# A change to a kernel

A Trainium2 kernel in Tile. Each change is traced through the code before it is run; then its result is given, and at the end why.

## The inputs

From the reference program:

~~~python
D_MODEL = 1024
BATCH = 1
SEQ = 256
DEPTH = 1
DEC_BATCH = 1
DEC_SEQ = 2048
PAST_LEN = 512
GRID_W = 64
N_HEADS = 4
HEAD_DIM = 64
V_DIM = 2 * HEAD_DIM
ATTN_WIDTH = N_HEADS * V_DIM
QK_WIDTH = N_HEADS * 2 * HEAD_DIM
N_FOUR_GROUPS = 4
FOUR_GROUP = 128
FOUR_WIDTH = N_FOUR_GROUPS * FOUR_GROUP
PROJ_WIDTH = 2 * QK_WIDTH + ATTN_WIDTH + FOUR_WIDTH
MIX_WIDTH = ATTN_WIDTH + FOUR_WIDTH
D_FF = 4 * D_MODEL
ROPE_BASE = 10000.0
ROPE_AXIS_DIM = HEAD_DIM // 2
Q_BLOCK = 128
EPS = 1e-6
kernel_name = "hybrid_diffattn_fnet_prefix_dit_step"
_drawn_inputs = setup_inputs
def setup_inputs(seed: int = 0) -> dict:
    key = jax.random.key(seed)
    ks = jax.random.split(key, 24)
    f32 = jnp.float32
    nrm = lambda k, shape, s: (jax.random.normal(k, shape, f32) * s)
    return {
        'x_prompt': nrm(ks[0], (BATCH, SEQ, D_MODEL), 1.0),
        'x_sample': nrm(ks[1], (DEC_BATCH, DEC_SEQ, D_MODEL), 1.0),
        'c': nrm(ks[2], (DEC_BATCH, D_MODEL), 1.0),
        'cache_k': nrm(ks[3], (DEC_BATCH, DEPTH, PAST_LEN, N_HEADS, 2, HEAD_DIM), 1.0),
        'cache_v': nrm(ks[4], (DEC_BATCH, DEPTH, PAST_LEN, N_HEADS, V_DIM), 1.0),
        'c_ctx': nrm(ks[5], (D_MODEL,), 1.0),
        'w_mod': nrm(ks[6], (DEPTH, D_MODEL, 6 * D_MODEL), 0.5 * D_MODEL ** -0.5),
        'b_mod': nrm(ks[7], (DEPTH, 6 * D_MODEL), 0.02),
        'norm1_g': 1.0 + nrm(ks[8], (DEPTH, D_MODEL), 0.02),
        'w_in': nrm(ks[9], (DEPTH, D_MODEL, PROJ_WIDTH), D_MODEL ** -0.5),
        'q_norm_g': 1.0 + nrm(ks[10], (DEPTH, HEAD_DIM), 0.02),
        'k_norm_g': 1.0 + nrm(ks[11], (DEPTH, HEAD_DIM), 0.02),
        'lambda_q1': nrm(ks[12], (DEPTH, HEAD_DIM), 0.1),
        'lambda_k1': nrm(ks[13], (DEPTH, HEAD_DIM), 0.1),
        'lambda_q2': nrm(ks[14], (DEPTH, HEAD_DIM), 0.1),
        'lambda_k2': nrm(ks[15], (DEPTH, HEAD_DIM), 0.1),
        'subln_g': 1.0 + nrm(ks[16], (DEPTH, V_DIM), 0.02),
        'w_four': nrm(ks[17], (DEPTH, N_FOUR_GROUPS, FOUR_GROUP, FOUR_GROUP), FOUR_GROUP ** -0.5),
        'w_out': nrm(ks[18], (DEPTH, MIX_WIDTH, D_MODEL), MIX_WIDTH ** -0.5),
        'norm2_g': 1.0 + nrm(ks[19], (DEPTH, D_MODEL), 0.02),
        'w1': nrm(ks[20], (DEPTH, D_MODEL, D_FF), D_MODEL ** -0.5),
        'w2': nrm(ks[21], (DEPTH, D_FF, D_MODEL), D_FF ** -0.5),
    }
def setup_inputs(seed=0):
    import zlib
    import numpy as np
    out = dict(_drawn_inputs(seed))
    spreads = {}
    factors = {'cache_k': 4.783,
     'cache_v': 4.024,
     'norm1_g': 3.117,
     'q_norm_g': 8.0,
     'k_norm_g': 2.759,
     'lambda_q1': 8.0,
     'lambda_k1': 3.667,
     'lambda_q2': 64.0,
     'lambda_k2': 8.0,
     'subln_g': 23.943,
     'norm2_g': 6.17}
    for name, (base, spread) in spreads.items():
        noise = np.random.default_rng([zlib.crc32(name.encode()), seed]).standard_normal(out[name].shape)
        drawn = base * np.exp(spread * noise) if base else spread * noise
        out[name] = __import__('jax').numpy.asarray(drawn.astype(out[name].dtype))
    for name, factor in factors.items():
        out[name] = (out[name] * factor).astype(out[name].dtype)
    return out
~~~

## The kernel

This version passes the check below. Parts that the changes do not touch are left out, as marked.

~~~python
import math
from contextlib import ExitStack
import numpy as np
import concourse.bass as bass
import concourse.tile as tile
from concourse import mybir
from concourse.masks import make_identity
F32 = mybir.dt.float32
F32R = mybir.dt.float32r
AF = mybir.ActivationFunctionType
ALU = mybir.AluOpType
AX = mybir.AxisListType
PSUM = bass.MemoryType.PSUM
DRAM = bass.MemoryType.DRAM
P = 128
D = 1024
KD = D // P
# ... lines 18 to 22 left out
DFF = 4096
# ... lines 24 to 26 left out
TSTEP, AVS = 5.2, 6
FULL = (4, 14)
PSCALE = 512 / math.sqrt(256 * 128)
def f32(ap):
    return ap.bitcast(F32)
def body(tc, a, out):
    nc = tc.nc
    ctx = ExitStack()
    with ctx:
# ... lines 36 to 55 left out
        ident = cst("ident", [P, P])
# ... lines 57 to 61 left out
        modc = cst("modc", [P, 48, 2])
        scale1 = cst("scale1", [P, KD, 2])
        scale2 = cst("scale2", [P, KD, 2])
# ... lines 65 to 146 left out
        def mk_gate(pps, dst, c0, s, halves=(0, 1)):
            for hf in halves:
                pg = pps.tile([P, 512], F32, tag="pg", name=f"pg{c0}_{s}_{hf}", bufs=1)
                for j in range(4):
                    col = modc[:, c0 + hf * 4 + j, s:s + 1]
                    nc.tensor.matmul(pg[:, j * P:(j + 1) * P], col.to_broadcast([P, P]), ident, start=True, stop=True)
                nc.scalar.copy(dst[:, hf * 512:hf * 512 + 512], pg)
        def norm(pool, xt, nm, dst=None):
            junk = pool.tile([P, D], mybir.dt.bfloat16, tag="nsq", name=f"nsq{nm}", bufs=1)
# ... lines 156 to 158 left out
            rs = pool.tile([P, 1], F32, tag="nrs", name=f"nrs{nm}")
            pow_mhalf(rs, ss, 1)
            nc.vector.tensor_scalar_mul(xt if dst is None else dst, xt, rs)
        def mod_T(pool, pps, xn, scale, shift0, s, nm, bufs=1):
            hT = pool.tile([P, KD, P], F32, tag="hT", name=f"hT{nm}", bufs=bufs)
            for b in range(2):
                pt = pps.tile([P, 4, P], F32, tag="pt", name=f"pt{nm}_{b}")
# ... lines 166 to 168 left out
                for j in range(4):
                    k = b * 4 + j
                    nc.scalar.activation(hT[:, k, :], pt[:, j, :], AF.Identity,
                                         bias=modc[:, shift0 + k, s:s + 1], scale=scale[:, k, s:s + 1])
            return hT
        right = ExitStack()
        with ExitStack() as c1:
            p1 = c1.enter_context(tc.tile_pool(name="p1", bufs=2))
            wp = c1.enter_context(tc.tile_pool(name="p1w", bufs=1))
            pp = c1.enter_context(tc.tile_pool(name="p1p", bufs=2, space=PSUM))
            pps = c1.enter_context(tc.tile_pool(name="p0p", bufs=1, space=PSUM))
# ... lines 180 to 182 left out
            def t2r(nm):
                return po.tile([P, 512], F32R, tag="t2r", name=nm, bufs=6)
            X, HH, PJ, RS, QK = {}, {}, {}, {}, {}
# ... lines 186 to 203 left out
            def squares(i, m, single=False):
                if m == 0:
                    RS[i] = (p1.tile([P, 16], F32, tag="qss", name=f"qss{i}"), p1.tile([P, 16], F32, tag="qrs", name=f"qrs{i}"))
                ss, rs = RS[i]
                sq = t2(f"sq{i}_{m}")
                nc.scalar.activation(sq, PJ[i, m], AF.Square)
                nc.vector.tensor_reduce(ss[:, m * 8:m * 8 + 8], sq.rearrange("p (g d) -> p g d", d=64), axis=AX.X, op=ALU.add)
                c = slice(m * 8, m * 8 + 8) if single else slice(0, 16)
                if m == 1 or single:
                    nc.vector.tensor_scalar(ss[:, c], ss[:, c], 1.0 / 64, EPS, op0=ALU.mult, op1=ALU.add)
                    nc.gpsimd.tensor_tensor(rs[:, c], ss[:, c], mhalf[:, c], op=ALU.pow)
# ... lines 215 to 219 left out
            def qk_post(i, ms=(0, 1), dst=None):
# ... lines 221 to 224 left out
                rs = RS[i][1]
# ... lines 226 to 254 left out
            def head_T(src, nm):
                pt = pp.tile([P, 4, P], F32, tag="pt", name=f"pt{nm}")
# ... lines 257 to 259 left out
                ptf = pt.rearrange("p h t -> p (h t)")
# ... lines 261 to 344 left out
            with tc.manual_schedule():
                with tc.tile_pool(name="p0r", bufs=3) as rows, tc.tile_pool(name="p0m", bufs=KD - 3, side="right") as more:
# ... lines 347 to 356 left out
                    pt0 = [pp.tile([P, 4, P], F32, tag="pt", name=f"pta0_{b}") for b in range(2)]
# ... lines 358 to 375 left out
                with tc.tile_pool(name="p0h", bufs=6, reuse_waits="tile") as halves:
# ... lines 377 to 414 left out
                    pt1 = [pp.tile([P, 4, P], F32, tag="pt", name=f"pta1_{b}") for b in range(2)]
# ... lines 416 to 438 left out
                po = c1.enter_context(tc.tile_pool(name="p1o", bufs=2, reuse_waits="tile"))
# ... lines 440 to 449 left out
            wm, LAST = None, N1 - 1
# ... lines 451 to 557 left out
        with ExitStack() as c2:
            yp = c2.enter_context(tc.tile_pool(name="f_y", bufs=1, side="right", reuse_waits="tile"))
            ft = c2.enter_context(tc.tile_pool(name="f_t", bufs=2, reuse_waits="tile"))
            fw = c2.enter_context(tc.tile_pool(name="f_w", bufs=1, reuse_waits="tile"))
            pp = c2.enter_context(tc.tile_pool(name="f_p", bufs=2, space=PSUM, reuse_waits="tile"))
# ... lines 563 to 573 left out
            def pab(nm):
                return pp.tile([P, 512], F32, tag="ab", name=f"pab{nm}", bufs=5)
# ... lines 576 to 617 left out
            def even_odd(n, t):
                d, T = DD[n], n // P // 2
                ps = pp.tile([P, 512], F32, tag="y", name=f"rev{n}_{t}", bufs=3)
                nc.tensor.matmul(ps, jm, d[2 * T - 1 - t], start=True, stop=False)
                nc.tensor.matmul(ps, kn if t == 0 else k0, d[(2 * T - t) % (2 * T)], start=False, stop=True)
# ... lines 623 to 625 left out
                if t == 0:
                    V.tensor_copy(o[0:1, :], d[T][0:1, :])
# ... lines 628 to 633 left out
            def prep(n):
                for _ in range(min(n, len(PREP))):
                    fn, *args = PREP.pop(0)
                    fn(*args)
            def head_T2(m, pt):
                for h in range(H):
                    nc.tensor.transpose(pt[:, h * P:h * P + P], qko[m][:, h * P:h * P + P], ident)
                return [f32(x).rearrange("p (h t) -> p h t", h=H) for x in split(pt, f"qkT{LAST}_{m}")]
            with tc.manual_schedule():
                ptq = [pp.tile([P, 512], F32, tag="y", name=f"pt{LAST}_{m}", bufs=3) for m in range(2)]
# ... lines 644 to 646 left out
                jm, k0, kn = (fw.tile([P, P], F32, tag=x, name=x) for x in ("jm", "k0", "kn"))
                for t in (jm, k0, kn):
                    nc.gpsimd.memset(t, 0.0)
                nc.gpsimd.tensor_copy(jm[:, 1:P], ident[:, P - 1:0:-1])
                nc.gpsimd.tensor_copy(k0[:, 0:1], ident[:, 0:1])
                nc.gpsimd.tensor_scalar(kn[:, 0:1], ident[:, 0:1], -1.0, 0.0, op0=ALU.mult, op1=ALU.add)
# ... lines 653 to 667 left out
                A = [None] * 4
# ... lines 669 to 682 left out
                for nm in ("c256", "s256", "c1024", "s1024", "c512", "s512"):
                    MT[nm] = [dft(m, nm, t) for t, m in enumerate(mats[nm])]
# ... lines 685 to 690 left out
                for g in range(4):
                    B = ab(g, 1, [O[t] for t in range(4)], so, 512, "o")
# ... lines 693 to 702 left out
                for n, (ea, ma, eb, mb), w, p in (
# ... lines 704 to 707 left out
                    for g in range(4):
# ... lines 709 to 714 left out
                        if n == "e" and g == 0:
                            q_store(LAST, parts[1])
# ... lines 717 to 722 left out
        with ExitStack() as c3_:
            aks = [kv_even.enter_context(tc.tile_pool(name="a_ke", bufs=1, side="right", reuse_waits="tile")),
                   c3_.enter_context(tc.tile_pool(name="a_ko", bufs=1, side="right", reuse_waits="tile"))]
# ... lines 726 to 728 left out
            pS = c3_.enter_context(tc.tile_pool(name="a_ps", bufs=1, space=PSUM, reuse_waits="tile"))
# ... lines 730 to 756 left out
            class Group:
                def __init__(self, hd, g):
                    self.hd, self.g, self.nm = hd, g, f"{hd.nm}_{g}"
                    self.S, self.mx, self.sm, self.p0, self.p1, self.tot = {}, {}, {}, {}, {}, {}
                    self.pt, self.A = {}, {}
                    self.po = None
# ... lines 763 to 770 left out
                def bank(self, nm, tag):
                    if self.edge is not None:
                        self.edge += 1
                        tag = "pt" if self.edge % 7 > 4 else "S"
# ... lines 775 to 777 left out
                def fill(self, j, m, b):
# ... lines 779 to 784 left out
                    S = self.bank(f"S{self.nm}_{j}_{m}_{b}", "S")
# ... lines 786 to 793 left out
                def exp(self, j, m, b):
# ... lines 795 to 807 left out
                    nc.scalar.activation(dst, S, AF.Exp, bias=self.mx[j][:, m, 6:7], accum_out=self.sm[j][:, m, b:b + 1])
# ... lines 809 to 830 left out
                def tr(self, kb):
                    if not kb:
                        self.edge = -1 if self.last else None
                    pt = self.bank(f"pt{self.nm}_{kb}", "pt")
                    for t in range(2):
                        for j in range(2):
                            c = (t * 2 + j) * P
                            nc.tensor.transpose(pt[:, c:c + P], self.p0[j][:, (kb + t) * P:(kb + t + 1) * P], ident)
                    self.pt[kb] = pt
                def ah(self, kb):
                    full = kb in self.hd.vf
                    t = at.tile([P, 512], F32 if full else F32R, tag="af" if full else "ah", name=f"ah{self.nm}_{kb}", bufs=2 if full else 4)
                    nc.scalar.copy(t, self.pt[kb])
                    self.A[kb] = [t]
                def al(self, kb):
                    t = at.tile([P, 512], F32R, tag="al", name=f"al{self.nm}_{kb}", bufs=4)
                    nc.vector.tensor_sub(t, self.pt[kb], f32(self.A[kb][0]))
                    self.A[kb].append(t)
                def mul(self, kb):
                    if self.po is None:
                        self.po = pS.tile([P, 512], F32, tag="po", name=f"po{self.nm}")
                    A = self.A.pop(kb)
                    for t in range(2):
# ... lines 854 to 857 left out
                        if len(A) == 1:
                            nc.tensor.matmul(self.po[:, 0:256], self.hd.vf[kb][:, t, :], A[0][:, c], start=first, stop=last)
                        else:
                            mm3(self.po[:, 0:256], self.hd.V[:, kb + t, 0, :], self.hd.V[:, kb + t, 1, :], A[0][:, c], A[1][:, c], first, last)
                def o1(self):
                    self.oT = at.tile([P, 256], F32, tag="oT", name=f"oT{self.nm}")
                    nc.scalar.copy(self.oT, self.po[:, 0:256])
                def o2(self):
                    for j in range(2):
                        nc.tensor.transpose(self.po[:, 256 + j * P:256 + j * P + P], self.oT[:, j * P:j * P + P], ident)
                def o3(self):
                    self.o = at.tile([P, 256], F32, tag="o", name=f"o{self.nm}")
                    nc.vector.tensor_copy(self.o, self.po[:, 256:512])
                def o4(self):
                    osq = at.tile([P, P], F32, tag="osq", name=f"osq{self.nm}", bufs=1)
                    self.oss = at.tile([P, 4], F32, tag="oss", name=f"oss{self.nm}")
                    for j in range(2):
                        nc.scalar.activation(osq, self.o[:, j * P:j * P + P], AF.Square, accum_out=self.oss[:, j:j + 1])
# ... lines 876 to 883 left out
            class Prompt(Group):
# ... lines 885 to 887 left out
                def scores(self, j):
                    self.S[j] = self.bank(f"S{self.nm}_{j}", "pt")
# ... lines 890 to 896 left out
                def exp(self, j):
# ... lines 898 to 900 left out
                    for m, d in enumerate((self.p0[j], self.p1[j])):
                        nc.scalar.activation(d, S[:, m * 256:m * 256 + 256], AF.Exp, bias=self.tl[j][:, m:m + 1],
                                             accum_out=self.tl[j][:, 2 + m:3 + m])
# ... lines 904 to 910 left out
                def ah(self):
                    t = at.tile([P, 512], F32R, tag="ahp", name=f"ah{self.nm}", bufs=1)
                    nc.scalar.copy(t, self.pt[0])
                    self.A[0] = [t]
                def al(self):
                    t = at.tile([P, 512], F32R, tag="alp", name=f"al{self.nm}", bufs=1)
                    nc.vector.tensor_sub(t, self.pt[0], f32(self.A[0][0]))
                    self.A[0].append(t)
                def mul(self):
                    self.po = self.bank(f"po{self.nm}", "pt")
                    super().mul(0)
                def o2(self):
                    self.po = self.bank(f"oo{self.nm}", "pt")
                    super().o2()
            ev = []
            def add(t, fn, *args):
                ev.append((t, len(ev), fn, args))
            T = TSTEP
            u = T / 5.0
            def load_wout():
# ... lines 931 to 934 left out
                for n, k in ((0, 0), (0, 1), (1, 2), (1, 3), (2, 4), (2, 5), (2, 6), (2, 7)):
                    w = f32(ts[n])[:, k % 2 * D:k % 2 * D + D] if n < 2 else f32(ts[n])[:, (k - 4) * D:(k - 3) * D]
                    nc.sync.dma_start(w, wv[:, k, :])
                    WOUT.append(w)
            for h in range(H):
                hd, hp = Head(0, h), Head(1, h)
                base = h * 32 * T
                add(base - 18 * T + 0.7 if h else -3.04 * T, hd.load_k)
                add(base - 14 * T + 0.7 if h else 0.9 * T, hd.load_v)
                add(base - 13 * T + 0.7 if h else 0.91 * T, hp.load_k)
                add(base - 13 * T + 0.71 if h else 0.92 * T, hp.load_v)
                gp, r = Prompt(hp, 0), base + 10 * T
                add(r - 2 * T, gp.qload)
                for j in range(2):
                    for t, fn in ((5.25, gp.scores), (5.85, gp.rowmax), (6.33, gp.exp), (8.0, gp.combine)):
                        add(r + t * u, fn, j)
                    r += 2 * T
                for t, fn, *args in ((5.25, gp.tr, 0), (6.33, gp.ah), (6.95, gp.al), (15.25, gp.mul), (16.33, gp.o1),
                                     (25.25, gp.o2), (25.9, gp.o3), (27.32, gp.o4), (28.557, gp.o5), (29.0, gp.o6)):
                    add(r + t * u, fn, *args)
                for g in range(hd.ng):
                    gr = Group(hd, g)
                    add(base - 2 * T + 0.6 * u if base else -3.03 * T, gr.qload)
                    for st in range(4):
                        j, m = divmod(st, 2)
                        t0 = base + st * T
                        for b in range(hd.nbk):
                            add(t0 - T + (0.76 + 0.66 * b) * u, gr.fill, j, m, b)
                            add(t0 - T + (1.26 + 0.66 * b) * u, gr.rowmax, j, m, b)
# ... lines 964 to 968 left out
                    for q in range(4):
                        w = base + (AVS + q) * T
# ... lines 971 to 976 left out
                        for n, kb in enumerate(order):
# ... lines 978 to 981 left out
                            add(w + T + (3.9 + 0.01 * n) * u, gr.mul, kb)
                    w = base + (AVS + 5) * T + 1.0 * u
                    for t, fn in ((0, gr.o1), (0.4, gr.o2), (0.75, gr.o3), (2.32, gr.o4), (3.557, gr.o5), (4.0, gr.o6)):
                        add(w + t * u, fn)
                    base += 4 * T
            add(base - 16 * T, load_wout)
            with tc.manual_schedule():
                for _, _, fn, args in sorted(ev, key=lambda e: (e[0], e[1])):
                    fn(*args)
        ORDER = (1, 6, 2, 7, 5, 4, 3)
        NF = DFF // P // 2
        w1s = a["w1"][0].rearrange("(k p) f -> p k f", p=P)
        RAW, HR = {}, {}
        def bf(q):
            b, f = divmod(q, NF)
            return b, (NF - 1 - f if b % 2 else f)
        def raw(nm, src):
            t = ms1.tile([P, 512], F32, tag="raw", name=nm, bufs=8)
            nc.sync.dma_start(t.rearrange("p (k f) -> p k f", f=src.shape[-1]) if len(src.shape) == 3 else t, src)
            return t
        def w_load(q):
            RAW[q] = {}
            for n in range(2):
                c0 = n * (DFF // 2) + bf(q)[1] * P
                for m in range(2):
                    nm = f"a{n + 1}{m + 1}"
                    RAW[q][nm] = raw(f"{nm}_{q}", w1s[:, 4 * m:4 * m + 4, c0:c0 + P])
        def hr_load(nm, src):
            t = ms1.tile([P, 4, 384], F32, tag="hr", name=nm, bufs=3)
            nc.sync.dma_start(t, src)
            return t
        def h_load(b, p):
            HR[b, p] = hr_load(f"hr{b}_{p}", hop[p][b])
# ... lines 1015 to 1018 left out
        def op(nm, shared=True):
# ... lines 1020 to 1029 left out
        def t_prep(n):
# ... lines 1031 to 1033 left out
            hi, lo = op(f"T{n}", n % (16 + AHEAD) < OPB)
            nc.scalar.copy(hi, src)
            nc.vector.tensor_sub(lo, src, f32(hi))
            TO[n] = hi, lo
        def s_load(m):
            i, r = divmod(m, 12)
            b, c = divmod(r, 4)
            SR[m] = hr_load(f"sr{m}", sop[PO[i]][b][:, 4 * c:4 * c + 4, :])
        def s_prep(m):
            src = SR[m // 2][:, m % 2 * 2:m % 2 * 2 + 2, :]
            pool, bufs = (ms2s, 2) if m % 3 < 2 else (own["t6"], 1)
            hi, lo = (pool.tile([P, 2, 384], F32R, tag=f"s{x}", name=f"s{x}{m}", bufs=bufs) for x in "hl")
            nc.scalar.copy(hi, src)
            nc.vector.tensor_sub(lo, src, f32(hi))
# ... lines 1048 to 1054 stand in the diff
        ITEMS.append((NQ - 1, 3))
        def wset(q):
            return q - 1 if q and q % NF == 0 else q
        WO5, HO, LO = {}, {}, []
        LEFT = {1: "a11", 2: "a12", 3: "s4", 4: "a22", 5: "s1", 6: "s2", 7: "s3"}
        def w_cast(n):
            if n < len(ITEMS):
                q, p = wset(ITEMS[n][0]), ITEMS[n][1]
                if (q, p) not in WO5:
                    WO5[q, p] = op(f"W{q}_{p}")
                    nc.scalar.copy(WO5[q, p][0], RAW[q][LEFT[p]])
                    LO.append((q, p))
        def w_low():
            for q, p in LO:
                hi, lo = WO5[q, p]
                nc.vector.tensor_sub(lo, RAW[q][LEFT[p]], f32(hi))
            LO.clear()
# ... lines 1072 to 1077 left out
        def h_prep(b, p):
            src = HR.pop((b, p))
            pool = hpa if p in (1, 6) else hp
# ... lines 1081 to 1083 left out
                nc.scalar.copy(hi[:, c, :], t)
                nc.vector.tensor_sub(lo[:, c, :], t, f32(hi[:, c, :]))
            HO[b, p] = hi, lo
        def w_ahead():
            R = RAW[0]
            for n in (1, 2):
                R[f"s{n}"] = f32(ms2s.tile([P, 2, 384], F32R, tag="sl", name=f"wsa{n}", bufs=2)).rearrange("p a b -> p (a b)")[:, 0:512]
            nc.vector.tensor_add(R["s1"], R["a21"], R["a22"])
            nc.vector.tensor_sub(R["s2"], R["s1"], R["a11"])
            nc.vector.tensor_sub(R["a21"], R["a11"], R["a21"])
            R["s3"] = R["a21"]
        def mlp_ahead(part):
            if part == 0:
                for n in range(2):
# ... lines 1098 to 1110 stand in the diff
        fss = cst("fss", [P, 4])
        with ExitStack() as c4, ExitStack() as c4x, ExitStack() as c4w:
            t4 = c4.enter_context(tc.tile_pool(name="o_t", bufs=2, reuse_waits="tile"))
            wp = c4.enter_context(tc.tile_pool(name="o_w", bufs=1, reuse_waits="tile"))
            tx = c4x.enter_context(tc.tile_pool(name="o_x", bufs=2, reuse_waits="tile"))
            wp0 = c4w.enter_context(tc.tile_pool(name="o_w0", bufs=1, reuse_waits="tile"))
            pp = c4.enter_context(tc.tile_pool(name="o_p", bufs=2, space=PSUM, reuse_waits="tile"))
            g1 = [wp.tile([P, D], F32, tag=f"g1_{s}", name=f"g1_{s}") for s in range(2)]
            WO = [[[q.tile([P, 512], F32R, tag=f"wo{x}{hf}_{k}", name=f"wo{x}{hf}_{k}") for k in range(KD)] for x in "hl"]
                  for hf, q in ((0, wp0), (1, wp))]
            M, XT, XN, HT, PS = {}, {}, {}, {}, {}
            def w_split(hf):
                c = slice(hf * 512, hf * 512 + 512)
                wh, wl = WO[hf]
                for k in range(KD):
                    nc.scalar.copy(wh[k], WOUT[k][:, c])
                    nc.vector.tensor_sub(wl[k], WOUT[k][:, c], f32(wh[k]))
            def mix_load(i):
                src = a["x_prompt"][0][i * P:i * P + P] if i < 2 else a["x_sample"][0][i * P - NP:i * P - NP + P]
                if i == LAST:
                    XT[i] = [f32(ms2s.tile([P, 2, 384], F32R, tag="sh", name=f"xo{i}_{hf}", bufs=2)).rearrange("p a b -> p (a b)")[:, 0:512]
                             for hf in range(2)]
                    for hf in range(2):
                        nc.sync.dma_start(XT[i][hf], src[:, hf * 512:hf * 512 + 512])
                else:
                    XT[i] = tx.tile([P, D], F32, tag="x", name=f"xo{i}", bufs=3)
                    nc.sync.dma_start(XT[i], src)
                am = tx.tile([P, 512], F32, tag="am", name=f"am{i}")
                nc.sync.dma_start(am, att[i])
                mT = tx.tile([P, 8, P], F32, tag="mT", name=f"mT{i}")
                nc.sync.dma_start(mT[:, 4:8, :], four[:, i * P:i * P + P].rearrange("(k p) t -> p k t", p=P))
                M[i] = am, mT
            def mix(i):
                am, mT = M[i]
                pm = pp.tile([P, 4, P], F32, tag="pm", name=f"pmx{i}", bufs=1)
                for k in range(4):
                    nc.tensor.transpose(pm[:, k, :], am[:, k * P:k * P + P], ident)
                nc.scalar.activation(mT[:, 0:4, :], pm, AF.Copy, scale=cols[:, 96:97])
                mh = t4.tile([P, KD, P], F32R, tag="mh", name=f"mh{i}")
                ml = t4.tile([P, KD, P], F32R, tag="ml", name=f"ml{i}")
                nc.vector.tensor_copy(mh, mT)
                nc.vector.tensor_sub(ml, mT, f32(mh))
# ... lines 1153 to 1163 stand in the diff
                gt = t4.tile([P, 512], F32, tag="gt", name=f"gt{i}_{hf}")
                nc.vector.tensor_mul(gt, PS.pop((i, hf)), g1[s][:, hf * 512:hf * 512 + 512])
                nc.vector.tensor_add(x_half(i, hf), x_half(i, hf), gt)
            def x_store(i):
                if i == LAST:
                    for hf in range(2):
                        nc.sync.dma_start(xnew[i][:, hf * 512:hf * 512 + 512], XT[i][hf])
                else:
                    nc.sync.dma_start(xnew[i], XT[i])
            def x_norm(i):
                XN[i] = t4.tile([P, D], F32, tag="xn", name=f"xn{i}")
                norm(t4, XT[i], f"b{i}", XN[i])
            def finish(i):
                s = 1 if i < 2 else 0
                HT[i] = mod_T(t4, pp, XN.pop(i), scale2, 24, s, f"b{i}", bufs=4)
                t = i % NTH
                b, c = t // 3, slice(t % 3 * P, t % 3 * P + P)
                if i < NTH:
                    if t == NTH - 1:
                        for p, k in ((1, 0), (2, 4)):
                            nc.sync.dma_start(hop[p][b][:, :, c], HT[i][:, k:k + 4, :])
                    return
                ha, hb = HT.pop(t), HT.pop(i)
                b11, b21, b12, b22 = ha[:, 0:4, :], ha[:, 4:8, :], hb[:, 0:4, :], hb[:, 4:8, :]
                T = [t4.tile([P, 4, P], F32, tag="ht", name=f"ht{n}_{t}", bufs=6) for n in range(4)]
                nc.gpsimd.tensor_sub(T[0], b12, b11)
                nc.gpsimd.tensor_sub(T[1], b22, T[0])
                nc.gpsimd.tensor_sub(T[2], b22, b12)
                nc.gpsimd.tensor_sub(T[3], T[1], b21)
                for p, src in ((1, b11), (6, T[1]), (2, b21), (7, T[2]), (5, T[0]), (4, T[3]), (3, b22)):
# ... lines 1194 to 1222 stand in the diff
                        c4x.close()
# ... lines 1224 to 1248 stand in the diff
            pp = c5.enter_context(tc.tile_pool(name="m_p", bufs=2, space=PSUM, reuse_waits="tile"))
            PSB, U, G = {}, {}, {}
            def w_add(q, n):
                R = RAW[q]
                x, y, f = (("a21", "a22", nc.vector.tensor_add), ("s1", "a11", nc.vector.tensor_sub),
                           ("a11", "a21", nc.vector.tensor_sub), ("a12", "s2", nc.vector.tensor_sub))[n]
                t = t5.tile([P, 512], F32, tag=f"ws{n}", name=f"ws{n}_{q}", bufs=1)
                f(t, R[x], R[y])
                R[f"s{n + 1}"] = t
            TS = {}
            def ts_load(k):
                TS[k] = ms1.tile([P, 4, 384], F32, tag="hr", name=f"ts{k}", bufs=3).rearrange("p a b -> p (a b)").rearrange("p (n c) -> p n c", n=3)
                nc.sync.dma_start(TS[k][:, 0:2, :], w2s[:, 0, k, :].rearrange("p (n c) -> p n c", n=2))
                nc.sync.dma_start(TS[k][:, 2, :], w2s[:, 1, k, 512:1024])
# ... lines 1263 to 1267 left out
            def mms(q, p):
                b = q // NF
                bank = {1: "A", 2: "A", 6: "B", 7: "B", 5: "C", 3: "C", 4: "D"}[p]
                first = p in (1, 6, 5, 4)
                if first:
                    PSB[q, bank] = pp.tile([P, 384], F32, tag=f"p{bank}", name=f"p{bank}{q}")
                ps = PSB[q, bank]
                (wh, wl), (hh, hl) = WO5[wset(q), p], HO[b, p]
# ... lines 1276 to 1282 left out
            def squares():
                for q, nm, z in SQ:
                    g = t5.tile([P, 384], F32, tag=f"g{nm}", name=f"g{nm}_{q}")
                    nc.scalar.activation(g, z, AF.Relu)
                    nc.scalar.activation(g, g, AF.Square)
                    G[q, nm] = g
                SQ.clear()
            def post(q, p, ps):
                def new(nm):
                    U[q, nm] = t5.tile([P, 384], F32, tag=f"u{nm}", name=f"u{nm}_{q}")
                    return U[q, nm]
                if p == 1:
                    nc.scalar.copy(new("s"), ps)
                elif p == 6:
                    nc.vector.tensor_add(new("2"), ps, U[q, "s"])
                elif p == 2:
                    SQ.append((q, "11", ps))
                elif p == 7:
                    nc.vector.tensor_add(new("3"), ps, U[q, "s"])
                else:
                    z = new("z")
                    if p == 4:
                        nc.vector.tensor_sub(z, U[q, "3"], ps)
                    else:
                        nc.vector.tensor_add(z, ps, U[q, "3" if p == 5 else "2"])
                    SQ.append((q, {5: "22", 4: "21", 3: "12"}[p], z))
            def g_add(q, n):
                g11, g12, g21, g22 = (G[q, x] for x in ("11", "12", "21", "22"))
                t = t5.tile([P, 384], F32, tag="gs", name=f"gs{n}_{q}", bufs=4)
                if n == 0:
                    nc.gpsimd.tensor_add(t, g12, g22)
                elif n == 1:
                    nc.gpsimd.tensor_sub(t, G[q, 0], g11)
                elif n == 2:
                    nc.gpsimd.tensor_sub(t, g11, g12)
                else:
                    nc.gpsimd.tensor_sub(t, g21, G[q, 1])
                G[q, n] = t
            def g_stores(q, n):
                b, fp = bf(q)
# ... lines 1323 to 1393 stand in the diff
                        nxt = (q % NF - NF, p)
                        if nxt in ((-3, 5), (-3, 4), (-2, 1)):
                            h_load(b + 1, {5: 1, 4: 6, 1: 2}[p])
                        if nxt in ((-2, 2), (-2, 5)):
                            h_halves(b + 1, *{2: (7, "h"), 5: (5, "l")}[p])
                        if nxt in ((-1, 1), (-1, 6)):
                            h_load(b + 1, {1: 4, 6: 3}[p])
                    if q in TSETS and p == 6:
                        ts_load(TSETS.index(q))
                    if q - 1 in TSETS and p == 1:
                        ts_sum(TSETS.index(q - 1))
                    if q - 1 in TSETS and p == 7:
                        k = TSETS.index(q - 1)
                        nc.sync.dma_start(tsum[k], TS.pop(k))
                    if q and p in (2, 7, 5, 4):
                        if p == 2:
                            squares()
# ... lines 1411 to 1415 left out
                    if q == NQ - 1 and p == 7:
# ... lines 1417 to 1420 left out
                    if q == NQ - 1 and p == 4:
# ... lines 1422 to 1425 left out
                squares()
                s_prep(1)
                g_stores(NQ - 2, 1)
                g_stores(NQ - 1, 0)
                for n in range(4):
                    g_add(NQ - 1, n)
                g_stores(NQ - 1, 1)
        with ExitStack() as c6:
            wk = own["wk"] = c6.enter_context(tc.tile_pool(name="y_w", bufs=2, reuse_waits="tile"))
            t6 = own["t6"] = c6.enter_context(tc.tile_pool(name="y_t", bufs=2, reuse_waits="tile"))
            pp = c6.enter_context(tc.tile_pool(name="y_p", bufs=2, space=PSUM, reuse_waits="tile"))
            g2 = [wk.tile([P, D], F32, tag=f"g2_{s}", name=f"g2_{s}", bufs=1) for s in range(2)]
            UU, U3, X, ST = {}, {}, {}, []
            def target(p, t):
                return {2: (t, 0), 5: (t + NTH, 1), 3: (t, 1), 4: (t + NTH, 0)}.get(p)
# ... lines 1441 to 1446 left out
            def y_post(i, b, j, ps):
# ... lines 1448 to 1466 left out
                tt, hf = target(p, t)
                s = 1 if tt < 2 else 0
                nc.vector.tensor_mul(c, c, g2[s][:, hf * 512:hf * 512 + 512])
                nc.vector.tensor_add(c, c, X[j])
                dst = out[0][0][tt * P:tt * P + P] if s else out[1][0][tt * P - NP:tt * P - NP + P]
                ST.append((dst[:, hf * 512:hf * 512 + 512], c))
# ... lines 1473 to 1477 left out
            for i in range(7):
                for k in range(16):
# ... lines 1480 to 1483 left out
                    elif k < AHEAD:
# ... lines 1485 to 1487 left out
            with tc.manual_schedule():
                pend, NM, loaded, KS = None, 7 * 24, 4, []
                for i in range(7):
                    for b in range(3):
                        ps = [pp.tile([P, 512], F32, tag="ps", name=f"ps{i}_{b}_{j}", bufs=6) for j in range(3)]
                        for k in range(16):
                            n, m = i * 16 + k, (i * 3 + b) * 8 + k // 2
                            for x in PREP.get((i, b, k), ()):
                                while loaded < 112 and loaded <= x + BLOCKS.get(PO[loaded // 16], 3):
# ... lines 1497 to 1517 left out
                            if i == 0 and b == 1 and k in (2, 6, 10, 14):
                                s, hf = divmod(k // 4, 2)
                                mk_gate(pp, g2[s], 40, s, (hf,))
# ... lines 1521 to 1537 left out
def _consts():
# ... lines 1539 to 1549 left out
    def odd(n, rows, scale):
# ... lines 1551 to 1554 left out
        return c * scale, s * scale
# ... lines 1556 to 1561 left out
    def part(v):
        b = v.astype(np.float32).view(np.uint32)
        return ((b + 0x7ff + ((b >> 12) & 1)) & np.uint32(0xfffff000)).view(np.float32)
    for n in ("2048", "1024", "512", "256"):
        for x in "cs":
            v = k[x + n]
            k[x + n] = np.stack([part(v), part(v - part(v))], 1)
# ... lines 1569 to 1572 left out
_OUTS = [(1, NP, D), (1, NS, D), (NP, 512), (NP, 512)]
def _build(nc, inputs):
# ... lines 1575 to 1581 left out
    outs = [nc.dram_tensor(f"out_{i}", s, F32, kind="ExternalOutput").ap() for i, s in enumerate(_OUTS)]
# ... lines 1583 to 1593 left out
~~~

## The check

Each version is built for the chip and then run in the instruction-level simulator with its race detector on. The run must end, and the outputs must be finite and agree with the reference within bounds. A version can fail by a data race, a semaphore race, a deadlock, NaN or inf, wrong values, a read of memory that it has not written, or a refusal by the build. The simulator fills memory that was never written with NaN and refuses most reads of bytes that still belong to an earlier tile. Tile gives a tile its slot at its first write; tiles of one tag take their slots in the order in which the code first writes them, while other ready work may be reordered; a deadlock over slots is found when the kernel is built. The race detector takes semaphore waits and drains, with what follows from them, as order. Queue order serves between TensorE's matmuls and transposes, except in the row-tile case below; on another engine it does not order a compute instruction's write after an earlier compute instruction's read, whatever the distance. It also counts as data races, when nothing orders them, two engines on one PSUM bank and 32-partition quadrant, reads included; two matmuls from different row tiles of one tiling mode into one bank and quadrant; and two Pool instructions in which different Q7 cores both read or both write the same 16 partitions, the cores being counted from each operand's start partition. A wait on an engine's compute instruction covers its earlier compute instructions. Most reads of SBUF or PSUM bytes last written under another tensor's name are refused, padding included.

## Change 1, to the kernel above

~~~diff
--- before.py
+++ after.py
@@ -1048,7 +1048,7 @@
             SO[m] = hi, lo
         LEAD = 4
         NQ = 3 * NF
-        TSETS = [b * NF + q for b, q0, w in ((0, 3, 5), (1, 1, 6), (2, 1, 5)) for q in range(q0, q0 + 2 * w, 2)]
+        TSETS = [b * NF + q for b, q0, w in ((0, 4, 5), (1, 1, 6), (2, 1, 5)) for q in range(q0, q0 + 2 * w, 2)]
         ITEMS = []
         for q in range(NQ):
             ITEMS += [(q, 1), (q, 6)] + ([(q - 1, 3)] if q else []) + [(q, 2), (q, 7), (q, 5), (q, 4)]
@@ -1098,13 +1098,16 @@
                     h_prep(0, ORDER[n])
                     w_cast(n)
                     w_low()
-                w_cast(2)
-                w_low()
-            else:
+            elif part == 1:
                 for n in range(2):
                     h_load(0, ORDER[n + 3])
+                w_cast(2)
                 w_cast(3)
+            else:
                 w_low()
+                R = RAW[0]
+                nc.vector.tensor_sub(R["a12"], R["a12"], R["s2"])
+                R["s4"] = R["a12"]
         NTH = NT // P // 2
         seq = [i + s * NTH for i in range(NTH) for s in range(2)]
         LAST = seq[-1]
@@ -1153,11 +1156,13 @@
                 M[i] = mh, ml
             def x_half(i, hf):
                 return XT[i][hf] if i == LAST else XT[i][:, hf * 512:hf * 512 + 512]
-            def out_mm(i, hf):
+            def out_mm(i, hf, k0=0, k1=KD):
                 mh, ml = M[i]
-                po = PS[i, hf] = pp.tile([P, 512], F32, tag="po", name=f"po4_{i}_{hf}", bufs=3)
+                if not k0:
+                    PS[i, hf] = pp.tile([P, 512], F32, tag="po", name=f"po4_{i}_{hf}", bufs=3)
+                po = PS[i, hf]
                 wh, wl = WO[hf]
-                for k in range(KD):
+                for k in range(k0, k1):
                     mm3(po, mh[:, k, :], ml[:, k, :], wh[k], wl[k], k == 0, k == KD - 1)
             def out_post(i, hf):
                 s = 1 if i < 2 else 0
@@ -1194,29 +1199,42 @@
                     nc.sync.dma_start(hop[p][b][:, :, c], src)
             with tc.manual_schedule():
                 N4 = len(seq)
-                mix_load(seq[0])
-                mix_load(seq[1])
+                s0, s1, s2 = seq[:3]
+                mix_load(s0)
+                mix_load(s1)
+                mix(s0)
                 w_split(0)
-                mix(seq[0])
-                out_mm(seq[0], 0)
-                mk_gate(pp, g1[1], 16, 1)
-                mix(seq[1])
+                out_mm(s0, 0, 0, 4)
+                mix(s1)
+                out_mm(s0, 0, 4)
+                mk_gate(pp, g1[1], 16, 1, (0,))
                 w_split(1)
                 kv_even.close()
                 ms1 = ctx.enter_context(tc.tile_pool(name="m_s1", bufs=2, side="right"))
                 ms2s = ctx.enter_context(tc.tile_pool(name="m_s2s", bufs=2, side="right", reuse_waits="tile"))
-                mix_load(seq[2])
-                out_mm(seq[1], 0)
-                mk_gate(pp, g1[0], 16, 0)
-                out_post(seq[0], 0)
-                out_mm(seq[0], 1)
-                out_post(seq[1], 0)
-                for n, i in enumerate(seq):
-                    if n > 1:
-                        out_mm(i, 0)
-                    if n and n + 1 < N4:
+                mix_load(s2)
+                out_mm(s1, 0)
+                mk_gate(pp, g1[0], 16, 0, (0,))
+                out_post(s0, 0)
+                out_mm(s0, 1)
+                mk_gate(pp, g1[1], 16, 1, (1,))
+                out_post(s1, 0)
+                mix(s2)
+                out_post(s0, 1)
+                x_store(s0)
+                x_norm(s0)
+                mix_load(seq[3])
+                out_mm(s1, 1)
+                mk_gate(pp, g1[0], 16, 0, (1,))
+                out_post(s1, 1)
+                x_store(s1)
+                x_norm(s1)
+                finish(s0)
+                for n, i in enumerate(seq[2:], 2):
+                    out_mm(i, 0)
+                    if n < N4 - 1:
                         mix(seq[n + 1])
-                    if 0 < n < N4 - 2:
+                    if n < N4 - 2:
                         mix_load(seq[n + 2])
                     if n == N4 - 1:
                         c4w.close()
@@ -1224,25 +1242,26 @@
                         ms2 = ctx.enter_context(tc.tile_pool(name="m_s2", bufs=2, side="right", reuse_waits="tile"))
                         c5r = ExitStack()
                         hpa = c5r.enter_context(tc.tile_pool(name="m_ha", bufs=1, side="right", reuse_waits="tile"))
+                    out_post(i, 0)
+                    if n == N4 - 1:
                         mlp_ahead(0)
-                    if n > 1:
-                        out_post(i, 0)
-                    if n:
-                        finish(seq[n - 1])
-                        out_mm(i, 1)
+                    finish(seq[n - 1])
+                    out_mm(i, 1)
                     if n == N4 - 1:
                         mlp_ahead(1)
                     out_post(i, 1)
+                    if n == N4 - 1:
+                        mlp_ahead(2)
                     x_store(i)
                     if n < N4 - 1:
                         x_norm(i)
-                    if n == N4 - 4:
+                    if n == N4 - 7:
                         w_load(0)
-                        for p in ORDER[:3]:
-                            h_load(0, p)
-                        w_load(1)
+                    if n in (N4 - 6, N4 - 5, N4 - 4):
+                        h_load(0, ORDER[n - N4 + 6])
                     if n == N4 - 3:
                         w_ahead()
+                        w_load(1)
         with c5r, ExitStack() as c5:
             hp = c5.enter_context(tc.tile_pool(name="m_h", bufs=1, reuse_waits="tile"))
             t5 = c5.enter_context(tc.tile_pool(name="m_t", bufs=2, reuse_waits="tile"))
@@ -1323,71 +1342,85 @@
                 for p, x in (((1, "11"), (4, "22"), (2, "21")) if n == 0 else ((5, 0), (6, 1), (7, 2), (3, 3))):
                     nc.sync.dma_start(sop[p][b][:, fp, :], G[q, x])
             FIN = {}
+            def flat(nm):
+                return ms1.tile([P, 4, 384], F32, tag="hr", name=nm, bufs=3).rearrange("p a b -> p (a b)")
             def fin_norm():
                 rs = fss[:, 3:4]
+                xn = FIN["x"] = flat("xnf")
                 for hf in range(2):
-                    junk = t5.tile([P, 384], F32, tag="gs", name=f"nsqf{hf}", bufs=4).bitcast(mybir.dt.bfloat16)[:, 0:512]
-                    nc.scalar.activation(junk, XT[LAST][hf], AF.Square, accum_out=fss[:, hf:hf + 1])
+                    nc.scalar.activation(xn[:, hf * 512:hf * 512 + 512], XT[LAST][hf], AF.Square, accum_out=fss[:, hf:hf + 1])
                 nc.vector.tensor_add(fss[:, 2:3], fss[:, 0:1], fss[:, 1:2])
                 nc.vector.tensor_scalar(fss[:, 2:3], fss[:, 2:3], 1.0 / D, EPS, op0=ALU.mult, op1=ALU.add)
                 pow_mhalf(rs, fss[:, 2:3], 1)
-                xn = f32(hp.tile([P, 4, 384], F32R, tag="mhh3", name="xnf")).rearrange("p a b -> p (a b)")
+            def fin_scale():
                 for hf in range(2):
-                    nc.vector.tensor_scalar_mul(xn[:, hf * 512:hf * 512 + 512], XT[LAST][hf], rs)
-                FIN["x"] = xn
-            def flat(nm):
-                return ms1.tile([P, 4, 384], F32, tag="hr", name=nm, bufs=3).rearrange("p a b -> p (a b)")
-            def fin_T():
-                h = FIN["h"] = flat("hf")[:, 0:1024].rearrange("p (k t) -> p k t", t=P)
-                for n, (bank, k0, k1) in enumerate((("C", 0, 3), ("D", 3, 6), ("D", 6, 8))):
-                    pt = pp.tile([P, 384], F32, tag=f"p{bank}", name=f"ptf{n}")
-                    for k in range(k0, k1):
-                        nc.tensor.transpose(pt[:, (k - k0) * P:(k - k0 + 1) * P], FIN["x"][:, k * P:(k + 1) * P], ident)
-                    for k in range(k0, k1):
-                        nc.scalar.activation(h[:, k, :], pt[:, (k - k0) * P:(k - k0 + 1) * P], AF.Identity,
-                                             bias=modc[:, 24 + k, 0:1], scale=scale2[:, k, 0:1])
+                    nc.vector.tensor_scalar_mul(FIN["x"][:, hf * 512:hf * 512 + 512], XT[LAST][hf], fss[:, 3:4])
+            def fin_T(n):
+                if n == 0:
+                    FIN["h"] = flat("hf")[:, 0:1024].rearrange("p (k t) -> p k t", t=P)
+                h = FIN["h"]
+                bank, k0, k1 = (("C", 0, 3), ("D", 3, 6), ("D", 6, 8))[n]
+                pt = pp.tile([P, 384], F32, tag=f"p{bank}", name=f"ptf{n}")
+                for k in range(k0, k1):
+                    nc.tensor.transpose(pt[:, (k - k0) * P:(k - k0 + 1) * P], FIN["x"][:, k * P:(k + 1) * P], ident)
+                for k in range(k0, k1):
+                    nc.scalar.activation(h[:, k, :], pt[:, (k - k0) * P:(k - k0 + 1) * P], AF.Identity,
+                                         bias=modc[:, 24 + k, 0:1], scale=scale2[:, k, 0:1])
             FC = slice(2 * P, 3 * P)
             def fin_load():
                 FIN["a"] = flat("haf")[:, 0:1024].rearrange("p (n k t) -> p n k t", n=2, t=P)
                 for n, p in enumerate((1, 2)):
                     nc.sync.dma_start(FIN["a"][:, n], hop[p][2][:, :, FC])
-            def fin_sums():
-                T = flat("tf").rearrange("p (n k t) -> p n k t", n=3, t=P)
+            def fin_sums(n):
                 b11, b21, b12, b22 = FIN["a"][:, 0], FIN["a"][:, 1], FIN["h"][:, 0:4, :], FIN["h"][:, 4:8, :]
-                nc.gpsimd.tensor_sub(T[:, 0], b12, b11)
-                nc.gpsimd.tensor_sub(T[:, 1], b22, T[:, 0])
-                nc.gpsimd.tensor_sub(b12, b22, b12)
-                nc.gpsimd.tensor_sub(T[:, 2], T[:, 1], b21)
-                FIN["t"] = ((5, T[:, 0]), (6, T[:, 1]), (7, b12), (4, T[:, 2]), (3, b22))
+                if n == 0:
+                    T = FIN["T"] = flat("tf").rearrange("p (n k t) -> p n k t", n=3, t=P)
+                    nc.vector.tensor_sub(T[:, 0], b12, b11)
+                    nc.vector.tensor_sub(T[:, 1], b22, T[:, 0])
+                else:
+                    T = FIN["T"]
+                    nc.vector.tensor_sub(b12, b22, b12)
+                    nc.vector.tensor_sub(T[:, 2], T[:, 1], b21)
+                    FIN["t"] = ((5, T[:, 0]), (6, T[:, 1]), (7, b12), (4, T[:, 2]), (3, b22))
             def fin_store():
                 for p, t in FIN["t"]:
                     nc.sync.dma_start(hop[p][2][:, :, FC], t)
-            FINISH = {1: (fin_norm,), 3: (fin_T,), 4: (fin_load,), 6: (fin_sums,), 7: (fin_store,)}
+            FINISH = {10: (fin_norm, ()), 12: (fin_scale, ()), 13: (fin_T, (0,)), 14: (fin_T, (1,)), 15: (fin_T, (2,)),
+                      16: (fin_load, ()), 19: (fin_sums, (0,)), 21: (fin_sums, (1,)), 22: (fin_store, ())}
+            def casts(n):
+                return n + LEAD + 1 if n > 6 else (4, 5, 6, 7, 8, 10, 11)[n]
+            NCAST = [4]
             with tc.manual_schedule():
-                w_cast(LEAD)
                 for n, (q, p) in enumerate(ITEMS):
                     b, last = q // NF, q % NF == NF - 1 and q // NF < 2
-                    w_low()
-                    w_cast(n + LEAD + 1)
-                    squares()
                     if n < 4:
                         h_prep(0, ORDER[n + 2])
-                        if n + 5 < 7:
+                        if n < 2:
                             h_load(0, ORDER[n + 5])
+                    w_low()
+                    while NCAST[0] < casts(n):
+                        w_cast(NCAST[0])
+                        NCAST[0] += 1
+                    squares()
                     ps = mms(q, p)
-                    for fn in FINISH.get(n, ()):
-                        fn()
+                    fn, args = FINISH.get(n, (None, ()))
+                    if fn:
+                        fn(*args)
                     if n == 5:
                         h_prep(0, 3)
+                    early = q == 0 and p == 6
+                    if early:
+                        post(q, p, ps)
                     nw = q + 1
-                    if p == 1 and wset(q) == q:
+                    if q and p == 1 and wset(q) == q:
                         w_add(q, 3)
                     if nw < NQ and wset(nw) == nw:
-                        for x in {6: (0, 1), 2: (2,)}.get(p, ()):
+                        for x in ({7: (0, 1), 5: (2,)} if q == 0 else {6: (0, 1), 2: (2,)}).get(p, ()):
                             w_add(nw, x)
                     if p == 7 and q + 2 < NQ and wset(q + 2) == q + 2:
                         w_load(q + 2)
-                    post(q, p, ps)
+                    if not early:
+                        post(q, p, ps)
                     if last:
                         h_prep(b + 1, p)
                     if b < 2:
~~~

### Trace

1. Hunks in diff order.
 - `TSETS`: the first start moves from 3 to 4. Touches `ts_load`, `ts_sum`, tag `hr` (3 bufs).
 - `mlp_ahead`: now three parts. The last writes `a12 - s2` into `a12` and names it `s4` (tag `raw`, 8 bufs).
 - `out_mm`: gains a k range (tag `po`, 3 bufs).
 - Output-phase prologue: `mix`, `mk_gate` halves, `mix_load`, `x_norm` and `finish` reordered (tags `x`, `am`, `mT`, `mh`, `po`, `pg`, `xn`).
 - Output loop: starts at n=2; `mlp_ahead` parts, `w_load` and `h_load` move.
 - `fin_*`: split up and moved to n=10..22. `xnf` moves to tag `hr`, and the sums move to the Vector engine.
 - MLP loop: the casts are governed by `casts(n)` and `NCAST`; `w_add(0,3)` is dropped; `w_add(1,0)`, `w_add(1,1)`, `w_add(1,2)` and one `post` move (tags `ws0..3`, bufs=1).

2. TSETS. NF = 4096/128/2 = 16. The sets are 4,6,8,10,12, then 17..27, then 33..41, which is 16 as before. The last of block 0 loads at (12,6) and stores at (13,7). The first `h_load(1,1)` comes at (13,5), after (13,7). `hr` order closes.

3. Prologue. `po` tiles are s0_0, s1_0, s0_1, with `out_post(s0, 0)` ahead of the third; s1_1 comes after both `out_post(s1, 0)` and `out_post(s0, 1)`. Three slots suffice. `mix(s2)` needs the `mh` slot of s0, and `out_mm(s0, 1)` precedes it. `mix_load(seq[3])` needs the `x` slot of s0, and `x_store(s0)` and `x_norm(s0)` precede it. The split `out_mm` keeps start at k==0 and stop at k==KD-1. Both `g1` halves are written before the `out_post` that reads them: `g1[1]` half 1 before `out_post(s0, 1)`, `g1[0]` half 1 before `out_post(s1, 1)`.

4. Early loads. NTH = 9 and N4 = 18. Tokens t=0..2 are finished by `finish(seq[5])` at n=6, while `h_load(0, ...)` runs at n=12,13,14. The `hop` bytes are written first. `w_load(0)` at 11 precedes `w_ahead` at 15. Closed.

5. ITEMS indices: (0,1)0 (0,6)1 (0,2)2 (0,7)3 (0,5)4 (0,4)5; (1,1)6 (1,6)7 (0,3)8 (1,2)9 (1,7)10 (1,5)11 (1,4)12; (2,1)13 (2,6)14 (1,3)15 (2,2)16 (2,7)17 (2,5)18.

6. In-place `s4`. Items 2 and 3 are cast in part 1, and `w_low()` reads `a12` before the subtraction writes it, so the values hold. Slots: `w_load(2)` at n=3 wants four `raw` slots. `a12_0` as `s4` is read by the cast of item 8, at n=5 (`casts(5)` = 10), and by `w_low` at n=6. Is that a cycle? The load sits on the sync queue, the readers on Scalar and Vector. The printed lines put no sync instruction between n=3 and n=6 that those readers need. The load might simply wait, or a strict builder order might refuse it; this stays a risk, unsettled.

7. Cast schedule. Bounds for n=0..6 are 4,5,... as the tuple gives: (4,5,6,7,8,10,11). With `NCAST = [4]` and `while NCAST[0] < casts(n)`, n=0 casts none, n=1 item 4, n=2 item 5, n=3 item 6, n=4 item 7, n=5 items 8 and 9, n=6 item 10. The tuple holds 4 at index 0 and 5 at index 1, so this list agrees. From n=7 the bound is n+5, exclusive: n=7 casts item 11, n=8 item 12, n=14 item 18. The old code called `w_cast(n + LEAD + 1)` inclusively: n=6 cast item 11, n=13 cast item 18. The steady lead is therefore one item shorter. Each item still reaches `mms` in time: item 11 is cast at 7, lowered at 8, used at 11.

8. Does the shorter lead meet a slot? Tag `ws0` has `bufs=1`. `w_add(1,0)` at n=3 (q=0, p==7) makes `ws0_1`, which is `RAW[1]["s1"]`. `LEFT[5] = "s1"`, so item 11 reads it twice: `nc.scalar.copy` in `w_cast`, and `nc.vector.tensor_sub(lo, RAW[q][LEFT[p]], f32(hi))` in `w_low`.
 - n=7: `w_low()` runs first, with item 10 in `LO`. Then item 11 is cast and appended to `LO`.
 - Still n=7, (1,6): nw=2 and p==6, so `w_add(2, 0)` runs, and its `f(t, R[x], R[y])` is the first write of `ws0_2`.
 - n=8: `w_low()` reads `ws0_1` for item 11.
 The first write of `ws0_2` needs the one slot of `ws0_1`, whose last read comes later on the same Vector queue, under `tc.manual_schedule()`. The read cannot pass the write, and the write cannot have its slot before the read.

9. Test of that against the old order: item 11 was cast at n=6 and lowered at the start of n=7, just before `w_add(2,0)`. The old code was exactly tight, and the new one misses by one. The next trip repeats it: item 18 is cast at n=14 and lowered at n=15, while `w_add(3,0)` runs at n=14. Could `ws0_2` use another slot? `name=f"ws{n}_{q}", bufs=1` says no. Could the low read another tile? `RAW[1]["s1"]` is still `ws0_1`.

10. `fin_*`. `xnf` is written at 10 and 12 and last read at 15; `hf` from 13, `haf` at 16, `tf` at 19 in the slot of `xnf`; the store at 22 precedes `ts_load` at (4,6), n=28. `pC`: C1 lives from 11 to 15, and `ptf0` at 13 has the other slot. `pD`: D1 is read at 12, and `ptf1` and `ptf2` come at 14 and 15. The Vector sums read SBUF and write SBUF, which is legal. Closed.

11. Weighing. The certain fault is the one-slot cycle on `ws0` at n=7, on every schedule, as both instructions are on one engine in fixed order. The `raw` wait of step 6 would, if it fails, also be a slot deadlock. The rest closes. The forecast is a deadlock over tile slots, found when the kernel is built.

Verdict before the run: it deadlocks (chance of passing: 4 in 100).

### Result

The version deadlocked.

~~~text
DeadlockException: Deadlock detected!
Tile ws0_2_17561 (needed by I-17562, InstTensorTensor from kernel.py::1275) is waiting for a slot of tag 'ws0' of pool 'm_t' (bufs=1); all of that tag's slots are held by ws0_1_17455.
Tile a22_3_17642 (needed by I-17643, InstDMACopy from kernel.py::1000) is waiting for a slot of tag 'raw' of pool 'm_s1' (bufs=8); all of that tag's slots are held by a11_2_17459, a11_3_17636, a12_2_17461, a12_3_17638, a21_2_17463, a21_3_17640, a22_1_17125, a22_2_17465.
If the tiles on a line above must be live at the same time, raise bufs= for their tag or give some of them another tag.
  line 1622, in kernel: with tile.TileContext(nc, schedule_with_timeline_sim=True) as tc:
~~~

## Trying a fix

Steps 8 and 9 found this fault. The message's `ws0_2` waiting on `ws0_1`, `bufs=1`, is theirs; `a22_3` waits on `a22_1`, which item 12's later cast would release. `casts` must cover item 11 at n=6, as an exclusive bound of n+6.

~~~diff
--- before.py
+++ after.py
@@ -1389,5 +1389,5 @@
                       16: (fin_load, ()), 19: (fin_sums, (0,)), 21: (fin_sums, (1,)), 22: (fin_store, ())}
             def casts(n):
-                return n + LEAD + 1 if n > 6 else (4, 5, 6, 7, 8, 10, 11)[n]
+                return n + LEAD + 2 if n > 5 else (4, 5, 6, 7, 8, 10)[n]
             NCAST = [4]
             with tc.manual_schedule():
~~~

Items 10 and 11 are cast at n=6 and lowered at the start of n=7, before `w_add(2, 0)`; item 18 is lowered at n=14 before `w_add(3, 0)`. From n=6 the lead equals the old one, so the operand slots behind `op` likely hold as before. Item 12, lowered at n=8, frees `a22_1` before `w_load(3)` at n=10. The remaining risk is a fault in the moved finish or output code that the deadlock hid; the counts there close. Chance of passing: 85 in 100.

The patched version passed the check.

The run confirms that casting item 11 at n=6 clears the deadlock; the patched version was not run on a chip. The patch cures the fault and gives up only the one-item-shorter cast lead from n=6. "item 12's later cast would release" is inexact: its low read comes last. "must cover item 11 at n=6" is too strong, since moving `w_add(2, 0)` could also serve. The guess about `op` slots caused no failure, but it rests on lines of `op` that are left out.

## Why change 1 failed

With `bufs=1`, the next tile's first write waits for the old tile's last use. Under `tc.manual_schedule()`, a use placed later on the same Vector queue can never release it. The slot count comes from the code, and the slot wait from the message. Before the change, the inclusive call `w_cast(n + LEAD + 1)` let the next trip's opening `w_low()` read the source before `w_add`.

On a chip. The build stops while the instructions are being ordered, so no program exists and nothing reaches a chip.

The trace in hindsight. The forecast was right. Steps 7 and 8 decided it, and they hold.

The doubt of step 6, "this stays a risk, unsettled", is settled for this build. The `raw` holders include all four tiles of set 2, so `w_load(2)` got its slots, and no tile of set 0 is among the holders. The patched version leaves that load at n=3 and passes.

Step 4 took NTH = 9 though the line defining `NT` is left out. Step 6 argued over the sync queue with some loop lines left out.

To carry over. When a cast schedule is rewritten with a running counter, check whether its bound is inclusive, and that each tile's last read still comes before the first write that takes its slot, where both are on the same in-order queue.
